# A change to a kernel

A Trainium2 kernel in raw Bass. Each change is traced through the code before it is run; then its result is given, and at the end why.

## The inputs

From the reference program:

~~~python
D_MODEL = 1024
BATCH = 1
SEQ = 512
DEPTH = 1
CHUNK = 64
QBLOCK = 128
A_HEADS = 8
A_HEAD_DIM = 64
A_WIDTH = A_HEADS * A_HEAD_DIM
KV_RANK = 128
IDX_HEADS = 8
IDX_DIM = 64
IDX_TOPK_MAX = 256
IDX_W_SCALE = (IDX_HEADS ** -0.5) * (IDX_DIM ** -0.5)
ATTN_SCALE = A_HEAD_DIM ** -0.5
NUM_BUCKETS = 32
MAX_DISTANCE = 128
B_HEADS = 4
B_KEY_DIM = 128
B_VAL_DIM = 128
B_WIDTH = B_HEADS * B_VAL_DIM
B_FDIM = B_HEADS * B_KEY_DIM
COL_AQ = A_WIDTH
COL_CKV = KV_RANK
COL_IQ = IDX_HEADS * IDX_DIM
COL_IK = IDX_DIM
COL_IW = IDX_HEADS
COL_HQ = B_FDIM
COL_HF = B_FDIM
COL_HI = B_WIDTH
COL_HG = B_WIDTH
IN_WIDTH = COL_AQ + COL_CKV + COL_IQ + COL_IK + COL_IW + COL_HQ + COL_HF + COL_HI + COL_HG
N_EXPERTS = 64
TOP_K = 8
N_GROUPS = 8
TOPK_GROUPS = 4
EXPERT_DIM = 256
SHARED_DIM = 256
ROUTED_SCALE = 2.5
MOE_BLOCK = 512
DEEPNORM_ALPHA = (2 * DEPTH) ** 0.25
DEEPNORM_BETA = (8 * DEPTH) ** -0.25
kernel_name = "hybrid_dsa_hgrn2_moe_deepnorm_adaln"
def setup_inputs(seed: int = 0) -> dict:
    key = jax.random.key(seed)
    ks = jax.random.split(key, 26)
    L, D = DEPTH, D_MODEL
    nrm = jax.random.normal
    f32 = jnp.float32
    return {
        "x": nrm(ks[0], (BATCH, SEQ, D), f32),
        "c": nrm(ks[1], (BATCH, D), f32),
        "w_ada": nrm(ks[2], (L, D, 6 * D), f32) * (0.1 * D ** -0.5),
        "b_ada": nrm(ks[3], (L, 6 * D), f32) * 0.02,
        "w_in": nrm(ks[4], (L, D, IN_WIDTH), f32) * D ** -0.5,
        "kv_norm_g": 1.0 + 0.02 * nrm(ks[5], (L, KV_RANK), f32),
        "w_uk": nrm(ks[6], (L, A_HEADS, A_HEAD_DIM, KV_RANK), f32) * KV_RANK ** -0.5,
        "w_uv": nrm(ks[7], (L, A_HEADS, KV_RANK, A_HEAD_DIM), f32) * (DEEPNORM_BETA * KV_RANK ** -0.5),
        "rel_bias": nrm(ks[8], (NUM_BUCKETS, A_HEADS), f32) * 0.5,
        "hgrn_lb": nrm(ks[9], (L, B_FDIM), f32),
        "gnorm_g": 1.0 + 0.02 * nrm(ks[10], (L, B_VAL_DIM), f32),
        "w_out": nrm(ks[11], (L, D, D), f32) * (DEEPNORM_BETA * D ** -0.5),
        "ln1_g": 1.0 + 0.02 * nrm(ks[12], (L, D), f32),
        "ln1_b": 0.02 * nrm(ks[13], (L, D), f32),
        "w_router": nrm(ks[14], (L, D, N_EXPERTS), f32) * D ** -0.5,
        "router_bias": 0.01 * nrm(ks[15], (L, N_EXPERTS), f32),
        "w_gate": nrm(ks[16], (L, N_EXPERTS, D, EXPERT_DIM), f32) * D ** -0.5,
        "w_up": nrm(ks[17], (L, N_EXPERTS, D, EXPERT_DIM), f32) * D ** -0.5,
        "w_down": nrm(ks[18], (L, N_EXPERTS, EXPERT_DIM, D), f32) * (DEEPNORM_BETA * EXPERT_DIM ** -0.5),
        "ws_gate": nrm(ks[19], (L, D, SHARED_DIM), f32) * D ** -0.5,
        "ws_up": nrm(ks[20], (L, D, SHARED_DIM), f32) * D ** -0.5,
        "ws_down": nrm(ks[21], (L, SHARED_DIM, D), f32) * (DEEPNORM_BETA * SHARED_DIM ** -0.5),
        "ln2_g": 1.0 + 0.02 * nrm(ks[22], (L, D), f32),
        "ln2_b": 0.02 * nrm(ks[23], (L, D), f32),
    }
def setup_inputs(seed=0):
    import zlib
    import numpy as np
    out = dict(_drawn_inputs(seed))
    spreads = {}
    factors = {'kv_norm_g': 5.013, 'gnorm_g': 2.901, 'ln2_g': 2.823, 'ln2_b': 2.909}
    for name, (base, spread) in spreads.items():
        noise = np.random.default_rng([zlib.crc32(name.encode()), seed]).standard_normal(out[name].shape)
        drawn = base * np.exp(spread * noise) if base else spread * noise
        out[name] = __import__('jax').numpy.asarray(drawn.astype(out[name].dtype))
    for name, factor in factors.items():
        out[name] = (out[name] * factor).astype(out[name].dtype)
    return out
~~~

## The kernel

This version passes the check below. Parts that the changes do not touch are left out, as marked.

~~~python
from contextlib import ExitStack
import concourse.bass as bass
import numpy as np
from concourse import mybir
F32 = mybir.dt.float32
BF16 = mybir.dt.bfloat16
I32 = mybir.dt.int32
ALU = mybir.AluOpType
ACT = mybir.ActivationFunctionType
AX_X = mybir.AxisListType.X
P = 128
T, D = 512, 1024
NT = T // P
KD = D // P
HA, DA, R = 8, 64, 128
TOPK = 128
HB, DK = 4, 128
NE, ED, NG, TG, EK = 64, 256, 8, 4, 8
KF = ED // P
ALPHA = 2.0 ** 0.25
ATTN_SCALE = DA ** -0.5
IDX_SCALE = (8 ** -0.5) * (64 ** -0.5)
ROUTED_SCALE = 2.5
NEG = -1.0e30
FILL = -3.0e38
TAKEN = -3.4e38
RING = 4
W = 512
NBIAS = 640
LEVELS = [64, 32, 16, 8, 4, 2, 1]
MAXPASS = NT
UNROLL = 4
OOB = 4096
def level_masks():
    s, t = np.arange(P)[:, None], np.arange(P)[None, :]
    out = [(s // (2 * m) == t // (2 * m)) & (s % (2 * m) < m) & (t % (2 * m) >= m) for m in LEVELS]
    return np.stack(out + [s == t], 1).astype(np.uint8).reshape(P, -1)
def bucket_onehot():
    starts = [8, 12, 16, 23, 32, 46, 64, 91]
    out = np.zeros((32, NBIAS), np.float32)
    for m in range(NBIAS):
        rel = m - (T - 1)
        n = abs(rel)
        b = n if n < 8 else 7 + sum(n >= x for x in starts)
        out[b + (16 if rel > 0 else 0), m] = 1.0
    return out
def build(nc, x, c, w_ada, b_ada, w_in, kv_norm_g, w_uk, w_uv, rel_bias, hgrn_lb, gnorm_g, w_out,
          ln1_g, ln1_b, w_router, router_bias, w_gate, w_up, w_down, ws_gate, ws_up, ws_down,
          ln2_g, ln2_b, out):
    x_t = x[0].rearrange("(t p) d -> p t d", p=P)
# ... lines 51 to 56 left out
    vbias_d = nc.dram_tensor("bias_by_position", (HA, P, NBIAS), F32).ap()
    u2_d = nc.dram_tensor("u2_rows", (T, D), F32).ap()
    y_d = nc.dram_tensor("expert_rows", (T * EK + P, D), F32).ap()
    with ExitStack() as ctx:
        def sb(name, shape, dt=F32, at=ctx):
            return at.enter_context(nc.sbuf_tensor(name, shape, dt))
        def sem(name):
            return ctx.enter_context(nc.semaphore(name))
        ps = [ctx.enter_context(nc.psum_tensor(f"ps{i}", [P, 512], F32)) for i in range(8)]
# ... lines 66 to 105 left out
        relb = sb("relb", [32, HA], at=trunk)
        ccol = sb("ccol", [P, 2, KD], at=trunk)
        bcol = sb("bcol", [P, 2, KD], at=trunk)
        mcol = sb("mcol", [P, 2, KD], at=trunk)
        small = sb("small", [P, 192], at=trunk)
        onehot = prob[0:32].rearrange("p a n -> p (a n)")[:, 0:NBIAS]
        vb = oT[0:HA].rearrange("p a n -> p (a n)")[:, 0:NBIAS]
        xin = big1
        scores = big1
        b_log, ke = big1[:, 0:2, :].rearrange("p a n -> p (a n)"), big1[:, 2:4, :].rearrange("p a n -> p (a n)")
# ... lines 116 to 121 left out
        PT = big1[:].rearrange("p a (h n) -> p a h n", n=P)
        yaT = iqT
        r1, u2 = big1[:, 0:2, :], big1[:, 2:4, :]
        trunk.close()
        wx = sb("wx", [P, UNROLL, 6, D])
        acc = sb("acc", [P, NT, D])
        xg = sb("xg", [P, 2, D])
        xT = sb("xT", [P, 2, KD, P])
        yb_ = sb("yrow", [P, 2, D])
        hs = sb("hs", [P, 2, ED])
        hT = sb("hT", [P, 2, KF, P])
        sel1 = sb("sel1", [P, 2, NT, P], BF16)
        gates = sb("gates", [P, NT, NE])
        akey = sb("akey", [P, NT, NE])
        posr = sb("posr", [P, NT, MAXPASS * NE + 8])
        idxf = sb("idxf", [P, 2])
        idx = sb("idx", [P, 4], I32)
        slot8 = sb("slot8", [P, NT, EK])
        slot8i = sb("slot8i", [P, NT * EK], I32)
        gate8 = sb("gate8", [P, NT * EK])
        rt = sb("rt", [P, 6, NT * NE])
        grp = sb("grp", [P, NT * 8 * 12])
        maskb = sb("maskb", [P, NT, NE], BF16)
        nit = sb("nit", [1, 2], I32)
        u2T = wx[:, 1, 0:4, :].rearrange("p a (b n) -> p (a b) n", n=T)
        const_ready = sem("const_ready")
        small_loaded = sem("small_loaded")
        x_loaded = sem("x_loaded")
        ring_full = [sem(f"ring_full{i}") for i in range(RING)]
        ada_used = sem("ada_used")
        z_used = sem("z_used")
        acc_ready = sem("acc_ready")
        cols_summed = sem("cols_summed")
        cols_ready = sem("cols_ready")
        xt_done = sem("xt_done")
        ut_ready = sem("ut_ready")
        z_done = sem("z_done")
        z_evac = sem("z_evac")
        rel_done = sem("rel_done")
        rel_relu = sem("rel_relu")
        rel_used = sem("rel_used")
        sel_ready = sem("sel_ready")
        ckv_ready = sem("ckv_ready")
        ckv_var = sem("ckv_var")
# ... lines 166 to 222 left out
            def __init__(self, eng, own):
                self.eng, self.own, self.n = eng, own, 0
            def __call__(self, ins):
                ins.then_inc(self.own, 1)
                self.n += 1
            def wait(self):
                self.eng.wait_ge(self.own, self.n)
# ... lines 230 to 241 left out
        def unit_full(eng, n):
            eng.wait_ge(ring_full[n % RING], full_at[n])
        def unit_free(eng, n):
            eng.wait_ge(ada_used if units[n][0] == "ada" else z_used, used_before[n])
        zs = list(range(17 + 12))
        block_cols = [0, 128, 384, 768]
        NSMALL = 13
        NSTEP = NT * HA + 4
# ... lines 250 to 280 left out
        y2_done = sem("y2_done")
        y2_act = sem("y2_act")
        y2_dve = sem("y2_dve")
# ... lines 284 to 287 left out
        gathered = [sem(f"gathered{i}") for i in range(2)]
        xt2_done = sem("xt2_done")
        xt2_act = sem("xt2_act")
        xt2_dve = sem("xt2_dve")
        w_full = [sem(f"w_full{i}") for i in range(UNROLL)]
        y_stored = sem("y_stored")
# ... lines 294 to 306 left out
        VIRT = NT
        def slot_weights(s):
            w = wx[:, s, :, :].rearrange("p a n -> p (a n)")
            return (w[:, 0:2048].rearrange("p (j n) -> p j n", j=KD), w[:, 2048:4096].rearrange("p (j n) -> p j n", j=KD),
                    w[:, 4096:6144].rearrange("p (j n) -> p j n", j=KF))
        def flat_weights(s):
            w = wx[:, s, :, :].rearrange("p a n -> p (a n)")
            return w[:, 0:2048], w[:, 2048:4096], w[:, 4096:6144]
        def steps(eng):
            eng.wait_ge(route_ready, 1)
            return eng.value_load(nit[0:1, 0:1], min_val=NE, max_val=MAXPASS * NE)
        def sync_tail(sp):
# ... lines 319 to 322 left out
            def load(s, e):
                for dst, src in zip(flat_weights(s), (wg_v, wu_v, wd_v)):
                    sp.dma_start(dst, src[e] if isinstance(e, int) else src[bass.ds(e, 1)].rearrange("o p n -> (o p) n"))\
                        .then_inc(w_full[s], 16)
            load(0, 0)
            for t in range(NT):
# ... lines 329 to 334 left out
            load(3, 3)
            sp.wait_ge(y2_done, VIRT)
            load(1, 1)
            load(2, 2)
            n_steps = steps(sp)
            def store(u, row, waits, stored):
                sp.wait_ge(y_stored, stored)
                sp.wait_ge(y2_act, waits)
                sp.wait_ge(y2_dve, waits)
                sp.dma_start(y_d[bass.ds(row, P), :], yb_[:, u % 2, :]).then_inc(y_stored, 16)
            def first_row(col):
                return sp.value_load(base_i[0:1, bass.ds(col, 1)], min_val=0, max_val=T * EK)
            n16 = sp.snap(n_steps * 16)
            with sp.Fori(0, n_steps - UNROLL, UNROLL) as i:
                i16 = sp.snap(i * 16)
                for u in range(UNROLL):
# ... lines 351 to 353 left out
                    e = sp.snap((i + (UNROLL + u)) % NE)
                    sp.wait_ge(y2_done, done)
                    load(u, e)
                    store(u, row, done, stored)
# ... lines 358 to 367 left out
        def pool_tail(pool):
# ... lines 369 to 383 left out
            pool.memset(xg[:, 1, :], 0.0).then_inc(xg_zero, 1)
            pool.memset(posr[:, :, MAXPASS * NE:], -1.0e6).then_inc(xg_zero, 1)
            pool.memset(yb_[:, 0, 0:1], 0.0).then_inc(y_stored, 32)
            pool.memset(yb_[:, 1, 0:1], 0.0).then_inc(y_stored, 32)
            for t in range(2):
                pool.wait_ge(u2_stored[t], 32)
            pool.wait_ge(xg_zero, 3)
            def gather(col, buf, bound=T - 1):
                pool.indirect_dma_start(out=xg[:, buf, :], out_offset=None, in_=u2_d[:, :],
                                        in_offset=bass.IndirectOffsetOnAxis(ap=idx[:, col:col + 1], axis=0),
                                        bounds_check=bound, oob_is_err=False).then_inc(gathered[buf], 16)
            for k in range(2):
                pool.wait_ge(idx_ready, k + 1)
# ... lines 397 to 400 left out
            with pool.Fori(0, n_steps, UNROLL) as i:
                for u in range(UNROLL):
                    pool.wait_ge(idx_ready, i + (u + 3))
                    pool.reg_add(last, zero, T - 1)
                    gather((u + 2) % 4, u % 2, last)
            pool.wait_ge(y_stored, 16 * n_steps + 64)
            for b_ in range(2):
                pool.wait_ge(gathered[b_], 8 * n_steps + 16)
            for s in range(UNROLL):
                pool.wait_ge(w_full[s], 12 * n_steps)
            pool.reg_add(last, zero, T * EK - 1)
            for t in range(NT):
                if t >= 2:
                    pool.wait_ge(yg_used, t - 1)
                for k in range(EK):
                    pool.indirect_dma_start(out=yg[t % 2][:, k, :], out_offset=None, in_=y_d[0:T * EK, :],
                                            in_offset=bass.IndirectOffsetOnAxis(ap=slot8i[:, t * EK + k:t * EK + k + 1], axis=0),
                                            bounds_check=last, oob_is_err=False).then_inc(yg_loaded[t % 2], 16)
        def act_tail(act):
            act.wait_ge(rout_done, 1)
            act.activation(rt[:, 0, :], ps[6][:, 0:NT * NE], ACT.Exp, scale=-1.0).then_inc(rout_exp, 1)
            def silu_gate(n, u):
                act.wait_ge(gu_done, n + 1)
                if not isinstance(n, int) or n >= 2:
                    act.wait_ge(ht_done, n - 1)
                act.activation(hs[:, u % 2, :], ps[u % 2][:, 0:ED], ACT.Silu).then_inc(silu_ready, 1)
            def turned(n, u):
                act.wait_ge(ht_done, n + 1)
                if not isinstance(n, int) or n >= 2:
                    act.wait_ge(y2_done, n - 1)
                act.activation(hT[:, u % 2, :, :], ps[4][:, 0:ED].rearrange("p (j n) -> p j n", n=P),
                               ACT.Copy).then_inc(ht_ready, 1)
            def rows_half(col_wait):
                act.wait_ge(xt2_done, col_wait)
            for t in range(NT):
                silu_gate(t, t)
                turned(t, t)
                act.wait_ge(y2_done, t + 1)
                act.wait_ge(u2_stored[0], 32)
                act.wait_ge(u2_stored[1], 32)
                act.activation(acc[:, t, 0:512], ps[6][:], ACT.Copy).then_inc(y2_act, 1)
            act.wait_ge(xt2_done, 1)
            act.activation(xT[:, 0, 0:4, :], ps[2][:].rearrange("p (j n) -> p j n", n=P), ACT.Copy).then_inc(xt2_act, 1)
            n_steps = steps(act)
            with act.Fori(0, n_steps, UNROLL) as i:
                for u in range(UNROLL):
                    silu_gate(i + (VIRT + u), u)
                    act.wait_ge(xt2_done, i + (u + 2))
                    act.activation(xT[:, (u + 1) % 2, 0:4, :], ps[2][:].rearrange("p (j n) -> p j n", n=P),
                                   ACT.Copy).then_inc(xt2_act, 1)
                    turned(i + (VIRT + u), u)
                    act.wait_ge(y2_done, i + (VIRT + u + 1))
                    act.wait_ge(y_stored, 16 * i + (16 * u + 48))
                    act.activation(yb_[:, u % 2, 0:512], ps[6][:], ACT.Copy).then_inc(y2_act, 1)
            for t in range(NT):
                act.wait_ge(r_ready, NT + t + 1)
                act.activation(stat[:, 33:34], stat[:, 32:33], ACT.Sqrt).then_inc(r_std, 1)
        def pe_tail(pe):
            pe.wait_ge(u2t_ready, 2 * NT)
            for t in range(NT):
                for j in range(KD):
                    mm = pe.matmul(ps[6][:, t * NE:(t + 1) * NE], u2T[:, j, t * P:(t + 1) * P], wr[:, j, :],
                                   start=(j == 0), stop=(j == KD - 1))
            mm.then_inc(rout_done, 1)
            def gate_up(n, u, s, lhs):
                if not isinstance(n, int) or n >= 2:
                    pe.wait_ge(h_ready, n - 1)
                for k, w in enumerate(slot_weights(s)[0:2]):
                    for j in range(KD):
                        mm = pe.matmul(ps[u % 2][:, k * ED:(k + 1) * ED], lhs(j), w[:, j, :],
                                       start=(j == 0), stop=(j == KD - 1))
                mm.then_inc(gu_done, 1)
            def turn_h(n, u):
                pe.wait_ge(h_ready, n + 1)
                if not isinstance(n, int) or n >= 1:
                    pe.wait_ge(ht_ready, n)
                for j in range(KF):
                    mm = pe.transpose(ps[4][:, j * P:(j + 1) * P], hs[:, u % 2, j::KF], ident[:])
                mm.then_inc(ht_done, 1)
            def down(n, u, s):
                pe.wait_ge(ht_ready, n + 1)
                if not isinstance(n, int) or n >= 1:
                    pe.wait_ge(y2_act, n)
                    pe.wait_ge(y2_dve, n)
                w = slot_weights(s)[2]
                for half in range(2):
                    for j in range(KF):
                        mm = pe.matmul(ps[6 + half][:], hT[:, u % 2, j, :], w[:, j, half * 512:half * 512 + 512],
                                       start=(j == 0), stop=(j == KF - 1))
                mm.then_inc(y2_done, 1)
            def places():
                pe.wait_ge(mask_ready, 1)
                for t in range(NT):
                    for q in range(t):
                        pe.matmul(ps[2][:, t * NE:(t + 1) * NE], onesb[:], maskb[:, q, :], start=(q == 0), stop=False)
                    pe.matmul(ps[2][:, t * NE:(t + 1) * NE], trib[:], maskb[:, t, :], start=(t == 0), stop=True)
                for t in range(NT):
                    mm = pe.matmul(ps[3][:, 0:NE], onesb[:], maskb[:, t, :], start=(t == 0), stop=(t == NT - 1))
                mm.then_inc(pos_done, 1)
            pe.wait_ge(shared_loaded, 48)
            pe.wait_ge(rout_exp, 1)
            for t in range(NT):
                gate_up(t, t, 2, lambda j: u2T[:, j, t * P:(t + 1) * P])
                if t == 3:
                    places()
                turn_h(t, t)
                down(t, t, 2)
            def tokens_of(n, k):
                pe.wait_ge(hot_ready, n + 1)
                if not isinstance(n, int) or n >= 1:
                    pe.wait_ge(idx_ready, n)
                for t in range(NT):
                    pe.matmul(ps[5][:, 0:1], sel1[:, k % 2, t, :], tok_hi[:, t:t + 1], start=(t == 0), stop=False)
                    mm = pe.matmul(ps[5][:, 0:1], sel1[:, k % 2, t, :], tok_lo[:], start=False, stop=(t == NT - 1))
                mm.then_inc(idx_done, 1)
            def turn_rows(buf):
                for k in range(2):
                    for j in range(4):
                        mm = pe.transpose(ps[2 + k][:, j * P:(j + 1) * P], xg[:, buf, 4 * k + j::KD], ident[:])
                mm.then_inc(xt2_done, 1)
            tokens_of(0, 0)
            tokens_of(1, 1)
            pe.wait_ge(gathered[0], 16)
            turn_rows(0)
            n_steps = steps(pe)
            with pe.Fori(0, n_steps, UNROLL) as i:
                for u in range(UNROLL):
                    pe.wait_ge(w_full[u], 12 * i + 48)
                    pe.wait_ge(xt2_act, i + (u + 1))
                    pe.wait_ge(xt2_dve, i + (u + 1))
                    gate_up(i + (VIRT + u), u, u, lambda j: xT[:, u % 2, j, :])
                    pe.wait_ge(gathered[(u + 1) % 2], 8 * i + 16 * ((u + 1) // 2 + 1))
                    turn_rows((u + 1) % 2)
                    turn_h(i + (VIRT + u), u)
                    tokens_of(i + (u + 2), u)
                    down(i + (VIRT + u), u, u)
        def dve_tail(dve, step):
            sc, sel, gs, m_, tmp, tmp2 = (rt[:, k, :] for k in range(6))
            G = NT * NG
            def seq(ins):
                step(ins)
                step.wait()
            dve.wait_ge(rout_exp, 1)
            dve.wait_ge(tri8_ready, 2)
            seq(dve.tensor_scalar(sc, sc, 1.0, None, ALU.add))
            seq(dve.reciprocal(sc, sc))
            seq(dve.tensor_tensor(sel.rearrange("p (t e) -> p t e", e=NE), sc.rearrange("p (t e) -> p t e", e=NE),
                                  rbias[:].unsqueeze(1).broadcast_to([P, NT, NE]), ALU.add))
            for g in range(G):
                step(dve.max(grp[:, 8 * g:8 * g + 8], sel[:, 8 * g:8 * g + 8]))
            step.wait()
# ... lines 552 to 554 left out
            this = g4.unsqueeze(3).broadcast_to([P, NT, NG, NG])
            sq = lambda a: a.rearrange("p (t g h) -> p t g h", g=NG, h=NG)
            step(dve.tensor_tensor(sq(tmp), other, this, ALU.is_gt))
            seq(dve.tensor_tensor(sq(tmp2), other, this, ALU.is_equal))
# ... lines 559 to 563 left out
            seq(dve.tensor_scalar(gs[:, 3 * G:4 * G], gs[:, 2 * G:3 * G], -1.0, -FILL, ALU.add, ALU.mult))
            grouped = lambda a: a.rearrange("p (g e) -> p g e", e=8)
            seq(dve.tensor_tensor(grouped(sel), grouped(sel), gs[:, 2 * G:3 * G].unsqueeze(2).broadcast_to([P, G, 8]), ALU.mult))
            seq(dve.tensor_tensor(grouped(sel), grouped(sel), gs[:, 3 * G:4 * G].unsqueeze(2).broadcast_to([P, G, 8]), ALU.add))
# ... lines 568 to 615 left out
            def output_slots():
                for t in range(NT):
                    seq(dve.max(slot8[:, t, :], akey[:, t, :]))
                    seq(dve.tensor_scalar(slot8i[:, t * EK:(t + 1) * EK], slot8[:, t, :], -1.0, None, ALU.add))
                    hit = rt[:, 4:6, :].rearrange("p a n -> p (a n)").rearrange("p (k e) -> p k e", e=NE)
                    seq(dve.tensor_tensor(hit, akey[:, t, :].unsqueeze(1).broadcast_to([P, EK, NE]),
                                          slot8[:, t, :].unsqueeze(2).broadcast_to([P, EK, NE]), ALU.is_equal))
                    seq(dve.tensor_tensor(hit, hit, gates[:, t, :].unsqueeze(1).broadcast_to([P, EK, NE]), ALU.mult))
                    seq(dve.tensor_reduce(gate8[:, t * EK:(t + 1) * EK], hit, AX_X, ALU.add))
            def gate_times_up(n, u):
                dve.wait_ge(silu_ready, n + 1)
                dve.tensor_tensor(hs[:, u % 2, :], hs[:, u % 2, :], ps[u % 2][:, ED:2 * ED], ALU.mult).then_inc(h_ready, 1)
            for t in range(NT):
                gate_times_up(t, t)
                if t == 3:
                    places()
                dve.wait_ge(y2_done, t + 1)
                dve.wait_ge(u2_stored[0], 32)
                dve.wait_ge(u2_stored[1], 32)
                dve.tensor_copy(acc[:, t, 512:1024], ps[7][:]).then_inc(y2_dve, 1)
            output_slots()
            def one_hots(n, col, k):
                if not isinstance(n, int) or n >= 2:
                    dve.wait_ge(idx_done, n - 1)
                dve.tensor_tensor(sel1[:, k % 2, :, :], slot_row[:].unsqueeze(1).broadcast_to([P, NT, P]),
                                  col.broadcast_to([P, NT, P]), ALU.is_equal).then_inc(hot_ready, 1)
            def indices(n, k):
                dve.wait_ge(idx_done, n + 1)
                dve.tensor_scalar(idx[:, k % 4:k % 4 + 1], ps[5][:, 0:1], float(OOB), None, ALU.add).then_inc(idx_ready, 1)
            for k in range(2):
                one_hots(k, posr[:, :, k:k + 1], k)
                indices(k, k)
            dve.wait_ge(xt2_done, 1)
            dve.tensor_copy(xT[:, 0, 4:8, :], ps[3][:].rearrange("p (j n) -> p j n", n=P)).then_inc(xt2_dve, 1)
            n_steps = steps(dve)
            with dve.Fori(0, n_steps, UNROLL) as i:
                for u in range(UNROLL):
                    gate_times_up(i + (VIRT + u), u)
                    one_hots(i + (u + 2), posr[:, :, bass.ds(i + (u + 2), 1)], u)
                    dve.wait_ge(xt2_done, i + (u + 2))
                    dve.tensor_copy(xT[:, (u + 1) % 2, 4:8, :],
                                    ps[3][:].rearrange("p (j n) -> p j n", n=P)).then_inc(xt2_dve, 1)
                    indices(i + (u + 2), u + 2)
                    dve.wait_ge(y2_done, i + (VIRT + u + 1))
                    dve.wait_ge(y_stored, 16 * i + (16 * u + 48))
                    dve.tensor_copy(yb_[:, u % 2, 512:1024], ps[7][:]).then_inc(y2_dve, 1)
            dve.wait_ge(ln_loaded, 64)
            for t in range(NT):
                dve.wait_ge(yg_loaded[t % 2], 16 * EK * (t // 2 + 1))
                for k in range(EK):
                    ins = dve.scalar_tensor_tensor(out=acc[:, t, :], in0=yg[t % 2][:, k, :],
                                                   scalar=gate8[:, t * EK + k:t * EK + k + 1], in1=acc[:, t, :],
                                                   op0=ALU.mult, op1=ALU.add)
                    if k < EK - 1:
                        seq(ins)
                    else:
                        ins.then_inc(yg_used, 1)
                dve.wait_ge(yg_used, t + 1)
                seq(dve.tensor_tensor(acc[:, t, :], acc[:, t, :], mods[:, 3, :], ALU.mult))
                layernorm(dve, step, acc[:, t, :], x1[:, t, :], NT + t, row_out)
        block = ctx.enter_context(nc.Block())
        @block.sync
        def _(sp):
            sp.dma_start(xin[:], x_t).then_inc(x_loaded, 16)
            for n, (kind, parts) in enumerate(units):
                if n >= RING:
                    unit_free(sp, n - RING)
                src = {"ada": ada_v, "z": win_v, "out": wout_v}[kind]
                for at, col, w in parts:
                    sp.dma_start(ring[:, n % RING, :, at:at + w], src[:, :, col:col + w]).then_inc(ring_full[n % RING], 16)
                if n == ADA1 - 1:
                    sp.wait_ge(vb_ready, 1)
                    sp.dma_start(vbias_d, vb.unsqueeze(1).broadcast_to([HA, P, NBIAS])).then_inc(vb_stored, 16)
            sync_tail(sp)
        @block.gpsimd
        def _(pool):
            step = Steps(pool, p_seq)
            step(pool.memset(ident[:], 0.0))
            step(pool.memset(onesb[:], 1.0))
            pool.memset(ones[:], 1.0).then_inc(const_ready, 1)
            step.wait()
            pool.affine_select(out=ident[:], in_=ident[:], compare_op=ALU.not_equal, fill=1.0, base=0,
                               pattern=[[-1, P]], channel_multiplier=1).then_inc(const_ready, 1)
            pool.affine_select(out=trib[:], in_=onesb[:], compare_op=ALU.is_gt, fill=0.0, base=0,
                               pattern=[[1, P]], channel_multiplier=-1).then_inc(const_ready, 1)
            pool.wait_ge(const_ready, 2)
            pool.tensor_copy(identb[:], ident[:]).then_inc(const_ready, 1)
            pool.iota(slot_row[:], pattern=[[1, P]], base=0, channel_multiplier=0,
                      allow_small_or_imprecise_dtypes=True).then_inc(const_ready, 1)
            pool.iota(tok_hi[:], pattern=[[P, NT]], base=-OOB, channel_multiplier=0,
                      allow_small_or_imprecise_dtypes=True).then_inc(const_ready, 1)
            pool.iota(tok_lo[:], pattern=[[0, 1]], base=0, channel_multiplier=1,
                      allow_small_or_imprecise_dtypes=True).then_inc(const_ready, 1)
            pool.wait_ge(rel_done, 24)
            pool.memset(at_, 0.0).then_inc(at_zero, 1)
            pool_tail(pool)
        NCONST = 7
        @block.scalar
        def _(act):
            step = Steps(act, a_seq)
            def small_load(dst, src):
                act.dma_start(dst, src).then_inc(small_loaded, 16)
            small_load(ccol[:, 0, :], c[0].rearrange("(p j) -> p j", j=KD))
            small_load(bcol[:], b_ada[0, 0:2 * D].rearrange("(m p j) -> p m j", m=2, j=KD))
            small_load(kvg[:], kv_norm_g[0:1, :].broadcast_to([P, R]))
            small_load(gng[:], gnorm_g[0:1, :].broadcast_to([P, DK]))
            small_load(relb[:], rel_bias)
            small_load(onehot, onehot_d)
            small_load(wuk[:], w_uk[0].rearrange("(m a) e r -> (a e) m r", a=2))
            small_load(wuv[:], w_uv[0].rearrange("h r e -> r h e"))
            small_load(rbias[:], router_bias[0:1, :].broadcast_to([P, NE]))
            small_load(wr[:], w_router[0].rearrange("(p j) e -> p j e", j=KD))
            small_load(lmask[:].rearrange("p a n -> p (a n)"), masks_d)
            act.wait_ge(small_loaded, 16 * 11)
            act.activation(ccol[:, 1, :], ccol[:, 0, :], ACT.Silu).then_inc(cols_ready, 1)
            act.wait_ge(cols_ready, 3)
            for j in range(KD):
                act.wait_ge(xt_done, j + 1)
                act.activation(uT[:, j, :], ps[j % 4][:], ACT.Identity, scale=mcol[:, 1, j:j + 1],
                               bias=mcol[:, 0, j:j + 1]).then_inc(ut_ready, 1)
            zc = [0]
            def evac(dst, func=ACT.Identity, src=None, scale=1.0):
                n = zc[0]
                act.wait_ge(z_done, n + 1)
                act.activation(dst, ps[n % 4][:] if src is None else src(ps[n % 4]), func, scale=scale).then_inc(z_evac, 1)
                zc[0] += 1
            for m in range(4):
                evac(iqT[:, m, :])
            evac(ikT[:])
            for t in range(NT):
                act.wait_ge(z_done, zc[0] + 1)
                act.activation(iw[:, t, :], ps[zc[0] % 4][:, 0:8], ACT.Copy, scale=IDX_SCALE)
                evac(ckv[:, t, :], src=lambda b: b[:, 8:8 + R])
            n = 0
            for b in (3, 2, 1):
# ... lines 751 to 759 left out
            for h in range(HB):
                evac(qT[:, h * T:(h + 1) * T], ACT.Silu)
            for t in range(NT):
                evac(vg[:, t, 0, :])
            for t in range(NT):
                evac(vg[:, t, 1, :], ACT.Silu)
            for m in range(4):
                evac(aqT[:, m, :])
            act.wait_ge(vb_done, 2)
            act.activation(vb[:, 0:512], ps[6][0:HA, :], ACT.Copy)
            act.activation(vb[:, 512:NBIAS], ps[7][0:HA, 0:128], ACT.Copy).then_inc(vb_ready, 1)
            act.wait_ge(ckv_var, 1)
            act.activation(small[:, 8:12], small[:, 4:8], ACT.Sqrt).then_inc(ckv_std, 1)
            act.wait_ge(ct_done, 1)
            act.activation(cT[:], ps[4][:], ACT.Copy).then_inc(ct_ready, 1)
            act.wait_ge(lf_dve, 1)
            act.wait_ge(z_evac, zc[0])
# ... lines 777 to 792 left out
            for c_ in range(NT - 1):
                act.wait_ge(ket_done, c_ + 1)
                act.activation(ke_tok[:, c_, :], ps[c_][:], ACT.Copy).then_inc(ket_ready, 1)
            for c_ in range(NT):
                act.wait_ge(o_done, c_ + 1)
# ... lines 798 to 803 left out
                act.activation(ybT[:, :, c_ * P:(c_ + 1) * P], ps[c_ % 2][:].rearrange("p (h n) -> p h n", n=P),
                               ACT.Copy).then_inc(ybt_ready, 1)
            act.wait_ge(vb_stored, 16)
            act.dma_start(biasT, bass.AP(tensor=vbias_d.tensor, offset=vbias_d.offset + P - 1,
                                         ap=[[NBIAS - 1, P], [P * NBIAS, HA], [1, 512]])).then_inc(bias_loaded, 16)
            for m in range(4):
                act.dma_start(mods[:, m, :], b_ada[0:1, (2 + m) * D:(3 + m) * D].broadcast_to([P, D])).then_inc(brow_loaded, 16)
            act.dma_start(x1, x_t).then_inc(xre_loaded, 16)
            for h in range(HA):
                act.wait_ge(ql_done, h + 1)
                act.activation(q_lat[:, h, :], ps[h % 4][:], ACT.Copy, scale=ATTN_SCALE).then_inc(ql_ready, 1)
            act.wait_ge(ql_done, HA)
            act.dma_start(lnrow[:, 0, :], ln1_g[0:1, :].broadcast_to([P, D])).then_inc(ln_loaded, 16)
            act.dma_start(lnrow[:, 1, :], ln1_b[0:1, :].broadcast_to([P, D])).then_inc(ln_loaded, 16)
            for s in range(NSTEP):
# ... lines 819 to 828 left out
                if 0 <= s - 1 < NT * HA:
# ... lines 830 to 834 left out
                    act.activation(PT[:, 0:b + 1, h, :],
                                   ps[2 + n % 2][:, 0:P * (b + 1)].rearrange("p (k n) -> p k n", n=P),
                                   ACT.Copy).then_inc(pt_ready, 1)
                if s >= 2 and (s - 2) % 4 == 3 and s - 2 < NT * HA:
                    g = (s - 2) // 4
                    act.wait_ge(ot_done, g + 1)
                    if g >= 2:
                        act.wait_ge(y_done, g - 1)
                    act.activation(oT[:, g % 2, :], ps[4 + g % 2][:], ACT.Copy).then_inc(ot_ready, 1)
                if s >= 4 and (s - 4) % 8 == 7 and s - 4 < NT * HA:
                    b = (s - 4) // 8
                    act.wait_ge(yat_done, b + 1)
                    act.activation(yaT[:, :, b * P:(b + 1) * P], ps[7][:].rearrange("p (k n) -> p k n", n=P),
                                   ACT.Copy).then_inc(yat_ready, 1)
            for t in range(NT):
                act.wait_ge(r_ready, t + 1)
                act.activation(stat[:, 33:34], stat[:, 32:33], ACT.Sqrt).then_inc(r_std, 1)
                for k in range(2):
# ... lines 853 to 855 left out
                    act.activation(u2T[:, 4 * k:4 * k + 4, t * P:(t + 1) * P],
                                   ps[4 + k][:].rearrange("p (j n) -> p j n", n=P), ACT.Copy).then_inc(u2t_ready, 1)
            act_tail(act)
        @block.tensor
        def _(pe):
            pe.wait_ge(const_ready, NCONST)
            pe.wait_ge(x_loaded, 16)
            def x_chunk(j):
                if j >= 4:
                    pe.wait_ge(ut_ready, j - 3)
                for t in range(NT):
                    mm = pe.transpose(ps[j % 4][:, t * P:(t + 1) * P], xin[:, t, j::KD], ident[:])
                mm.then_inc(xt_done, 1)
# ... lines 869 to 879 left out
            def z_bank():
                n = zc[0]
                zc[0] += 1
                if n < 4:
                    pe.wait_ge(ut_ready, KD)
                else:
                    pe.wait_ge(z_evac, n - 3)
                return ps[n % 4]
            def feature_tile(unit, col):
                bank = z_bank()
                for j in range(KD):
                    mm = pe.matmul(bank[:], ring[:, unit % RING, j, col:col + P], uT[:, j, :],
                                   start=(j == 0), stop=(j == KD - 1))
                mm.then_inc(z_done, 1)
            def token_tile(unit, t, col, w):
                bank = z_bank()
                for j in range(KD):
                    mm = pe.matmul(bank[:, 0:w], uT[:, j, t * P:(t + 1) * P], ring[:, unit % RING, j, col:col + w],
                                   start=(j == 0), stop=(j == KD - 1))
                mm.then_inc(z_done, 1)
            def unit_done():
                pe.matmul(ps[6][:, 0:1], ident[:], ones[:, 0:1], start=True, stop=True).then_inc(z_used, 1)
# ... lines 902 to 919 left out
                    n += 1
            for unit in (Z0 + 2, Z0 + 3):
                unit_full(pe, unit)
                for m in range(4):
                    feature_tile(unit, m * P)
                unit_done()
            for unit in (Z0 + 4, Z0 + 5):
                unit_full(pe, unit)
                for t in range(NT):
                    token_tile(unit, t, 0, W)
                unit_done()
            unit_full(pe, Z0 + 6)
            for m in range(4):
                feature_tile(Z0 + 6, m * P)
            unit_done()
            pe.wait_ge(small_loaded, 16 * 11)
            pe.matmul(ps[6][0:HA, 0:512], relb[:], onehot[:, 0:512], start=True, stop=True).then_inc(vb_done, 1)
            pe.matmul(ps[7][0:HA, 0:128], relb[:], onehot[:, 512:NBIAS], start=True, stop=True).then_inc(vb_done, 1)
            pe.wait_ge(ckv_ready, NT)
            for t in range(NT):
                mm = pe.transpose(ps[4][:, t * P:(t + 1) * P], ckv[:, t, :], ident[:])
            mm.then_inc(ct_done, 1)
            pe.wait_ge(z_evac, zc[0])
            for L in range(1 + len(LEVELS)):
                if L == 0:
                    pe.wait_ge(lf_dve, 3)
                    k_, q_ = kT, qT
                else:
                    pe.wait_ge(qk_ready, L)
                    k_, q_ = ke, qe
                if L == 1:
# ... lines 951 to 967 left out
            def to_features(c_):
                pe.wait_ge(o_norm, c_ + 1)
                if c_ < 2:
                    pe.wait_ge(ket_ready, c_ + 1)
                else:
                    pe.wait_ge(ybt_ready, c_ - 1)
                for h in range(HB):
                    mm = pe.transpose(ps[c_ % 2][:, h * P:(h + 1) * P], adaacc[:, 1, h * P:(h + 1) * P], ident[:])
                mm.then_inc(ybt_done, 1)
# ... lines 977 to 1061 left out
            def project(t):
                if t >= 2:
                    pe.wait_ge(r_read, t - 1)
                for half in range(2):
                    for j in range(KD):
                        src = yaT if j < 4 else ybT
                        mm = pe.matmul(ps[2 * (t % 2) + half][:], src[:, j % 4, t * P:(t + 1) * P],
                                       ring[:, (OUT0 + half) % RING, j, :], start=(j == 0), stop=(j == KD - 1))
                mm.then_inc(wo_done, 1)
            def turn_u2(t):
                pe.wait_ge(u2_ready, t + 1)
                for k in range(2):
                    if t >= 1:
                        pe.wait_ge(u2t_ready, 2 * t - 1 + k)
                    for j in range(4):
                        mm = pe.transpose(ps[4 + k][:, j * P:(j + 1) * P], u2[:, t % 2, 4 * k + j::KD], ident[:])
                    mm.then_inc(u2t_done, 1)
# ... lines 1079 to 1091 left out
        def _(dve):
            step = Steps(dve, v_seq)
            def ada_unit(n, j, dst):
                if j == 0:
                    unit_full(dve, n)
                    ins = dve.tensor_scalar(dst, ring[:, n % RING, 0, :], ccol[:, 1, 0:1], None, ALU.mult)
                else:
                    step.wait()
                    ins = dve.scalar_tensor_tensor(out=dst, in0=ring[:, n % RING, j, :], scalar=ccol[:, 1, j:j + 1],
                                                   in1=dst, op0=ALU.mult, op1=ALU.add)
                if j == KD - 1:
                    ins.then_inc(ada_used, 1)
                else:
                    step(ins)
            dve.wait_ge(cols_ready, 1)
            for n in range(4):
                for j in range(KD):
                    ada_unit(n, j, big2[:, n // 2, (n % 2) * W:(n % 2) * W + W])
            dve.wait_ge(cols_summed, 1)
            dve.tensor_tensor(mcol[:, 0, :], ps[7][:, 0:KD], bcol[:, 0, :], ALU.add).then_inc(cols_ready, 1)
            dve.scalar_tensor_tensor(out=mcol[:, 1, :], in0=ps[7][:, KD:2 * KD], scalar=1.0, in1=bcol[:, 1, :],
                                     op0=ALU.add, op1=ALU.add).then_inc(cols_ready, 1)
            dve.wait_ge(z_evac, 9)
            for t in range(NT):
                step(dve.tensor_tensor_reduce(adaacc[:, 0, t * R:(t + 1) * R], ckv[:, t, :], ckv[:, t, :], 1.0 / R, 0.0, ALU.mult,
                                              ALU.add, small[:, t:t + 1]))
            step.wait()
            dve.tensor_scalar(small[:, 4:8], small[:, 0:4], 1e-6, None, ALU.add).then_inc(ckv_var, 1)
            n = 0
            for b in (3, 2, 1):
                w = P * (b + 1)
                sc = scores[:, b, 0:w]
                for h in range(8):
                    dve.wait_ge(rel_relu, n + 1)
                    if h == 0:
                        dve.tensor_scalar(sc, work[:, n % 2, 0:w], iw[:, b, 0:1], None, ALU.mult).then_inc(rel_used, 1)
                    else:
                        dve.wait_ge(rel_used, n)
                        dve.scalar_tensor_tensor(out=sc, in0=work[:, n % 2, 0:w], scalar=iw[:, b, h:h + 1], in1=sc,
# ... lines 1131 to 1170 left out
            def merge(L):
                li = len(LEVELS) if L == 0 else L - 1
                for h in range(HB):
                    dve.wait_ge(att_done, 4 * L + h + 1)
                    dve.copy_predicated(at_[:, h * 512:(h + 1) * 512].rearrange("p (c n) -> p c n", n=P),
                                        lmask[:, li, :].unsqueeze(1).broadcast_to([P, NT, P]),
                                        ps[4 * (L % 2) + h][:].rearrange("p (c n) -> p c n", n=P)).then_inc(att_used, 1)
# ... lines 1178 to 1291 left out
def kernel(**inputs):
# ... lines 1293 to 1300 left out
    for name in names:
        a = _np.ascontiguousarray(inputs[name])
        arrays[f"in_{name}"] = a
        args.append(nc.dram_tensor(f"in_{name}", a.shape, mybir.dt.from_np(a.dtype), kind="ExternalInput").ap())
    out = nc.dram_tensor("out_0", (1, T, D), F32, kind="ExternalOutput").ap()
# ... lines 1306 to 1310 left out
~~~

## The check

Each version is built for the chip and then run in the instruction-level simulator with its race detector on. The run must end, and the outputs must be finite and agree with the reference within bounds. A version can fail by a data race, a semaphore race, a deadlock, NaN or inf, wrong values, a read of memory that it has not written, or a refusal by the build. The simulator fills memory that was never written with NaN and refuses most reads of bytes that still belong to an earlier tile. The race detector takes semaphore waits and drains, with what follows from them, as order. Queue order serves between TensorE's matmuls and transposes, except in the row-tile case below; on another engine it does not order a compute instruction's write after an earlier compute instruction's read, whatever the distance. It also counts as data races, when nothing orders them, two engines on one PSUM bank and 32-partition quadrant, reads included; two matmuls from different row tiles of one tiling mode into one bank and quadrant; and two Pool instructions in which different Q7 cores both read or both write the same 16 partitions, the cores being counted from each operand's start partition. A wait on an engine's compute instruction covers its earlier compute instructions. Most reads of SBUF or PSUM bytes last written under another tensor's name are refused, padding included.

## Change 1, to the kernel above

~~~diff
--- before.py
+++ after.py
@@ -147,6 +147,7 @@
         const_ready = sem("const_ready")
         small_loaded = sem("small_loaded")
         x_loaded = sem("x_loaded")
+        c_loaded = sem("c_loaded")
         ring_full = [sem(f"ring_full{i}") for i in range(RING)]
         ada_used = sem("ada_used")
         z_used = sem("z_used")
@@ -442,16 +443,24 @@
             act.wait_ge(xt2_done, 1)
             act.activation(xT[:, 0, 0:4, :], ps[2][:].rearrange("p (j n) -> p j n", n=P), ACT.Copy).then_inc(xt2_act, 1)
             n_steps = steps(act)
-            with act.Fori(0, n_steps, UNROLL) as i:
+            def rows_out(i, u):
+                act.wait_ge(y2_done, i + (VIRT + u + 1))
+                act.wait_ge(y_stored, 16 * i + (16 * u + 48))
+                act.activation(yb_[:, u % 2, 0:512], ps[6][:], ACT.Copy).then_inc(y2_act, 1)
+            def expert(i, u):
+                silu_gate(i + (VIRT + u), u)
+                act.wait_ge(xt2_done, i + (u + 2))
+                act.activation(xT[:, (u + 1) % 2, 0:4, :], ps[2][:].rearrange("p (j n) -> p j n", n=P),
+                               ACT.Copy).then_inc(xt2_act, 1)
+                if not isinstance(i, int) or u >= 1:
+                    rows_out(i, u - 1)
+                turned(i + (VIRT + u), u)
+            for u in range(UNROLL):
+                expert(0, u)
+            with act.Fori(UNROLL, n_steps, UNROLL) as i:
                 for u in range(UNROLL):
-                    silu_gate(i + (VIRT + u), u)
-                    act.wait_ge(xt2_done, i + (u + 2))
-                    act.activation(xT[:, (u + 1) % 2, 0:4, :], ps[2][:].rearrange("p (j n) -> p j n", n=P),
-                                   ACT.Copy).then_inc(xt2_act, 1)
-                    turned(i + (VIRT + u), u)
-                    act.wait_ge(y2_done, i + (VIRT + u + 1))
-                    act.wait_ge(y_stored, 16 * i + (16 * u + 48))
-                    act.activation(yb_[:, u % 2, 0:512], ps[6][:], ACT.Copy).then_inc(y2_act, 1)
+                    expert(i, u)
+            rows_out(n_steps, -1)
             for t in range(NT):
                 act.wait_ge(r_ready, NT + t + 1)
                 act.activation(stat[:, 33:34], stat[:, 32:33], ACT.Sqrt).then_inc(r_std, 1)
@@ -523,17 +532,23 @@
             pe.wait_ge(gathered[0], 16)
             turn_rows(0)
             n_steps = steps(pe)
-            with pe.Fori(0, n_steps, UNROLL) as i:
+            def expert(i, u):
+                pe.wait_ge(w_full[u], 12 * i + 48)
+                pe.wait_ge(xt2_act, i + (u + 1))
+                pe.wait_ge(xt2_dve, i + (u + 1))
+                gate_up(i + (VIRT + u), u, u, lambda j: xT[:, u % 2, j, :])
+                tokens_of(i + (u + 2), u)
+                pe.wait_ge(gathered[(u + 1) % 2], 8 * i + 16 * ((u + 1) // 2 + 1))
+                turn_rows((u + 1) % 2)
+                if not isinstance(i, int) or u >= 1:
+                    down(i + (VIRT + u - 1), u - 1, (u - 1) % UNROLL)
+                turn_h(i + (VIRT + u), u)
+            for u in range(UNROLL):
+                expert(0, u)
+            with pe.Fori(UNROLL, n_steps, UNROLL) as i:
                 for u in range(UNROLL):
-                    pe.wait_ge(w_full[u], 12 * i + 48)
-                    pe.wait_ge(xt2_act, i + (u + 1))
-                    pe.wait_ge(xt2_dve, i + (u + 1))
-                    gate_up(i + (VIRT + u), u, u, lambda j: xT[:, u % 2, j, :])
-                    pe.wait_ge(gathered[(u + 1) % 2], 8 * i + 16 * ((u + 1) // 2 + 1))
-                    turn_rows((u + 1) % 2)
-                    turn_h(i + (VIRT + u), u)
-                    tokens_of(i + (u + 2), u)
-                    down(i + (VIRT + u), u, u)
+                    expert(i, u)
+            down(n_steps + (VIRT - 1), UNROLL - 1, UNROLL - 1)
         def dve_tail(dve, step):
             sc, sel, gs, m_, tmp, tmp2 = (rt[:, k, :] for k in range(6))
             G = NT * NG
@@ -648,17 +663,26 @@
             dve.wait_ge(xt2_done, 1)
             dve.tensor_copy(xT[:, 0, 4:8, :], ps[3][:].rearrange("p (j n) -> p j n", n=P)).then_inc(xt2_dve, 1)
             n_steps = steps(dve)
-            with dve.Fori(0, n_steps, UNROLL) as i:
+            def rows_out(i, u):
+                dve.wait_ge(y2_done, i + (VIRT + u + 1))
+                dve.wait_ge(y_stored, 16 * i + (16 * u + 48))
+                dve.tensor_copy(yb_[:, u % 2, 512:1024], ps[7][:]).then_inc(y2_dve, 1)
+            def expert(i, u):
+                col = slice(u + 2, u + 3) if isinstance(i, int) else bass.ds(i + (u + 2), 1)
+                one_hots(i + (u + 2), posr[:, :, col], u)
+                gate_times_up(i + (VIRT + u), u)
+                indices(i + (u + 2), u + 2)
+                dve.wait_ge(xt2_done, i + (u + 2))
+                dve.tensor_copy(xT[:, (u + 1) % 2, 4:8, :],
+                                ps[3][:].rearrange("p (j n) -> p j n", n=P)).then_inc(xt2_dve, 1)
+                if not isinstance(i, int) or u >= 1:
+                    rows_out(i, u - 1)
+            for u in range(UNROLL):
+                expert(0, u)
+            with dve.Fori(UNROLL, n_steps, UNROLL) as i:
                 for u in range(UNROLL):
-                    gate_times_up(i + (VIRT + u), u)
-                    one_hots(i + (u + 2), posr[:, :, bass.ds(i + (u + 2), 1)], u)
-                    dve.wait_ge(xt2_done, i + (u + 2))
-                    dve.tensor_copy(xT[:, (u + 1) % 2, 4:8, :],
-                                    ps[3][:].rearrange("p (j n) -> p j n", n=P)).then_inc(xt2_dve, 1)
-                    indices(i + (u + 2), u + 2)
-                    dve.wait_ge(y2_done, i + (VIRT + u + 1))
-                    dve.wait_ge(y_stored, 16 * i + (16 * u + 48))
-                    dve.tensor_copy(yb_[:, u % 2, 512:1024], ps[7][:]).then_inc(y2_dve, 1)
+                    expert(i, u)
+            rows_out(n_steps, -1)
             dve.wait_ge(ln_loaded, 64)
             for t in range(NT):
                 dve.wait_ge(yg_loaded[t % 2], 16 * EK * (t // 2 + 1))
@@ -676,8 +700,9 @@
         block = ctx.enter_context(nc.Block())
         @block.sync
         def _(sp):
-            sp.dma_start(xin[:], x_t).then_inc(x_loaded, 16)
             for n, (kind, parts) in enumerate(units):
+                if n == RING:
+                    sp.dma_start(xin[:], x_t).then_inc(x_loaded, 16)
                 if n >= RING:
                     unit_free(sp, n - RING)
                 src = {"ada": ada_v, "z": win_v, "out": wout_v}[kind]
@@ -715,8 +740,11 @@
             step = Steps(act, a_seq)
             def small_load(dst, src):
                 act.dma_start(dst, src).then_inc(small_loaded, 16)
-            small_load(ccol[:, 0, :], c[0].rearrange("(p j) -> p j", j=KD))
+            act.dma_start(ccol[:, 0, :], c[0].rearrange("(p j) -> p j", j=KD)).then_inc(c_loaded, 16)
+            act.wait_ge(c_loaded, 16)
+            act.activation(ccol[:, 1, :], ccol[:, 0, :], ACT.Silu).then_inc(cols_ready, 1)
             small_load(bcol[:], b_ada[0, 0:2 * D].rearrange("(m p j) -> p m j", m=2, j=KD))
+            act.wait_ge(ring_full[1], 16)
             small_load(kvg[:], kv_norm_g[0:1, :].broadcast_to([P, R]))
             small_load(gng[:], gnorm_g[0:1, :].broadcast_to([P, DK]))
             small_load(relb[:], rel_bias)
@@ -726,8 +754,6 @@
             small_load(rbias[:], router_bias[0:1, :].broadcast_to([P, NE]))
             small_load(wr[:], w_router[0].rearrange("(p j) e -> p j e", j=KD))
             small_load(lmask[:].rearrange("p a n -> p (a n)"), masks_d)
-            act.wait_ge(small_loaded, 16 * 11)
-            act.activation(ccol[:, 1, :], ccol[:, 0, :], ACT.Silu).then_inc(cols_ready, 1)
             act.wait_ge(cols_ready, 3)
             for j in range(KD):
                 act.wait_ge(xt_done, j + 1)
@@ -932,7 +958,7 @@
             for m in range(4):
                 feature_tile(Z0 + 6, m * P)
             unit_done()
-            pe.wait_ge(small_loaded, 16 * 11)
+            pe.wait_ge(small_loaded, 16 * 10)
             pe.matmul(ps[6][0:HA, 0:512], relb[:], onehot[:, 0:512], start=True, stop=True).then_inc(vb_done, 1)
             pe.matmul(ps[7][0:HA, 0:128], relb[:], onehot[:, 512:NBIAS], start=True, stop=True).then_inc(vb_done, 1)
             pe.wait_ge(ckv_ready, NT)
~~~

### Trace

1. Hunks in order.
 - New semaphore `c_loaded`.
 - `act_tail`: the loop body becomes `expert(i, u)`. `rows_out` is delayed by one step, the first four trips are peeled, and a last `rows_out(n_steps, -1)` follows. It touches ps[0], ps[1], ps[2], ps[4], ps[6], `hs`, `hT`, `xT`, `yb_`, and `silu_ready`, `ht_ready`, `y2_act`, `xt2_act`.
 - `pe_tail`: same peel. `down` moves one step later and `tokens_of` goes before `turn_rows`. It touches ps[0..7] and `sel1`.
 - `dve_tail`: same peel. `one_hots` goes first, `indices` goes before the `xt2_done` wait, and `rows_out` is delayed.
 - SP: the `xin` load is issued at n == RING.
 - ACT prologue: `ccol` is loaded on `c_loaded` and Silu'd at once. `bcol` is loaded next, then comes a wait on `ring_full[1]`, then nine more loads. The wait for `small_loaded` 16*11 is removed.
 - PE: `small_loaded` becomes 16*10.

2. Count of `small_load` calls after the change: bcol, kvg, gng, relb, onehot, wuk, wuv, rbias, wr, lmask. That is ten, so 160 is the exact total and PE's `16 * 10` means all have landed.

3. Tail, PE order at step n = i+VIRT+u: gate_up(n), tokens, turn_rows, down(n-1), turn_h(n). ACT order: silu(n), xT copy, rows_out(n-1), turned(n). Can these two lock each other? down(n-1) waits `ht_ready` n, given by turned(n-1) in ACT's previous step. rows_out(n-1) waits `y2_done` n, given by down(n-1). turned(n) waits `ht_done` n+1, given by turn_h(n), which waits only `h_ready` n+1 and `ht_ready` n. No cycle forms.

4. First trip, i=0, u=0 (n=4): down is skipped, since VIRT step 3 has run. turn_h(4) waits `ht_ready` 4, from turned(3,3). At u=1 down(4,0,0) waits `ht_ready` 5 and `y2_act` 4, both met. In the loop at i=4, u=0: down(7,-1,3) uses `hT[:, -1 % 2]` = buffer 1 and weight slot 3, which is right for step 7. Last: down(n_steps+3, 3, 3) gives `y2_done` n_steps+4, and `rows_out(n_steps, -1)` waits for exactly n_steps+4.

5. `y_stored` in rows_out(i, u-1): 16i + 16(u-1) + 48. At (4,-1) this is 96, and the old body at i=0, u=3 gave 96. At the end it is 16·n_steps+32, again the old last value. SP stores step n before it loads the slot after it; rows_out(n) needs gate_up(n+1), whose weights were loaded earlier, so one step of delay does not starve it. The exact `done` and `stored` values are left out.

6. Reuse of `hs` and the banks. silu(n) waits `ht_done` n-1, so turn_h(n-2) has read that half. gate_up(n) waits `h_ready` n-1, so gate_times_up(n-2) has finished with ps[u%2]. turned(n) waits `y2_done` n-1, covering down(n-2), the last reader of that `hT` half.

7. Moving `indices` removes its old precedence by `xt2_done` i+u+2. Does Pool's gather into `xg[:, u % 2]` still follow its last reader? Pool waits `idx_ready` i+u+3, given by indices(i+u+2). Before that DVE has passed `xt2_done` i+u+1, from the previous step (or `xt2_done` 1 before the peel). turn_rows of row i+u is increment i+u+1. At i=0, u=0: the gather into buffer 0 follows `xt2_done` 1, the read of buffer 0. Ordered.
 The `idx` column (u+2)%4 was last used by the gather of row i+u-2, already consumed. Ordered too.

8. `tokens_of` before `turn_rows`: it waits `hot_ready` i+u+3, now the first DVE action of the step, and `idx_ready` i+u+2 from the previous step. one_hots waits `idx_done` i+u+1, tokens of row i+u, which used the same `sel1` half. gate_times_up comes between and needs silu(n), hence gate_up(n), which precedes tokens on PE. No cycle.

9. The new `act.wait_ge(ring_full[1], 16)`: can different increments meet it? Unit 1's load is the first on that semaphore, and unit 5 is issued only after `unit_free(sp, 1)` on `ada_used`. DVE raises that after `unit_full` of unit 1. If unit 1 is one 512-column part, 16 is its load alone. Closed on that reading; the `units` list is left out.

10. The `xin` move: the load now sits after units 0..3 and before `unit_free(sp, 0)`. PE waits `x_loaded` 16 as before, and nothing that frees unit 0 depends on x, since the ada units need only `cols_ready` 1 and ring fills. No lock.

11. The removed `act.wait_ge(small_loaded, 16 * 11)` stood in front of the first `cols_ready` increment, so every waiter on `cols_ready` 1 inherited that all small loads had landed. Which readers used that?
 - `relb`, `onehot` on PE: own wait at 160.
 - `lmask` in merge: behind `att_done`, which PE issues after its 160 wait.
 - `ckv_std` follows ACT's `vb_done` 2, so it too is behind the 160 wait; the read of `kvg` is in left-out lines.
 - `wuk`, `wuv`, `wr`, `rbias`: used later still.
 - `ccol`: Silu follows `c_loaded` 16, and DVE's reads of `ccol[:, 1, ...]` follow `cols_ready` 1.
 - `bcol`: taken next; the read of `gng` is in left-out lines.

12. `bcol` is written by `small_load(bcol[:], ...)`, incrementing `small_loaded` only. It is read by `dve.tensor_tensor(mcol[:, 0, :], ps[7][:, 0:KD], bcol[:, 0, :], ALU.add)` and by the `scalar_tensor_tensor` with `in1=bcol[:, 1, :]`. DVE's waits ahead of them are `cols_ready` 1, the `unit_full` waits of units 0..3, own-step waits, and `cols_summed` 1. `cols_ready` 1 comes from a Silu on ACT issued before the `bcol` DMA is even started. The ring semaphores count SP's weight DMAs.

13. Could another printed wait carry it? ACT's wait on `ring_full[1]` comes after the issue of the `bcol` DMA, and no DVE wait descends from ACT past that point. Nor would issue order serve: the Trainium skill's DMA page says the completion semaphore is the ordering an author has, since nothing orders DMAs across the engines. `cols_summed` comes from PE in left-out lines whose printed predecessors are `const_ready` and `x_loaded`; no small-load wait is printed before it. An unchanged wait there for 16*11 could never be met by ten loads, and the old code needed none. So the `bcol` write and DVE's reads have no order between them.

14. Weighing. The tail re-pipelining closes on its counts. The first fault met is in the prologue: the `bcol` DMA write against the two `mcol` reads on DVE, unordered on every schedule. In time the small load would probably land well before four ada units are reduced, so values might look right, but the race detector goes by semaphores. Doubt remains only in the left-out PE lines ahead of `cols_summed`. The forecast is a data race on `bcol`.

Verdict before the run: it fails with a data race (chance of passing: 8 in 100).

### Result

The version failed with a data race.

~~~text
RaceCondition: Single-core race (core 0)
READ(bcol) without proper synchronization with prior op WRITE(bcol) that updates small_loaded to 16, but this READ only waited on small_loaded >= 0. The prior op is SDMA packets on HWDGE queue of Activation (qActDynamicHW) engines 0,1,2,3,4,5,6,7,8,9,10,11,12,13,14,15 (#1 on engine 0).
Prior Instruction I-570 : ACT DMACopy out=[dt.float32@bcol_set:[[16, 128], [8, 2], [1, 8]]] in=[dt.float32@in_b_ada_set:[[8, 128], [1024, 2], [1, 8]]] queue=qActDynamicHW mode=Copy oob_is_err=True cce_op=AluOpType.bypass single_packet=False ant_dge_precooked=True  update:S[small_loaded]+=16
Current Instruction I-3064 : DVE TensorTensor wait:S[cols_summed]>=1 out=[dt.float32@mcol_set:[[16, 128], [1, 8]]] in=[dt.float32@ps7_set:[[512, 128], [1, 8]], dt.float32@bcol_set:[[16, 128], [1, 8]]] op=AluOpType.add  update:S[cols_ready]++1
~~~

## Trying a fix

Steps 12 and 13 found this fault: the Activation queue's DMA I-570 writes `bcol` and raises only `small_loaded`, while DVE's I-3064 reads it behind `cols_summed` 1 with `small_loaded` counted as 0. DVE needs all ten loads counted, 160, since a partial count could come from other loads.

~~~diff
--- before.py
+++ after.py
@@ -1135,4 +1135,5 @@
                     ada_unit(n, j, big2[:, n // 2, (n % 2) * W:(n % 2) * W + W])
             dve.wait_ge(cols_summed, 1)
+            dve.wait_ge(small_loaded, 16 * 10)
             dve.tensor_tensor(mcol[:, 0, :], ps[7][:, 0:KD], bcol[:, 0, :], ALU.add).then_inc(cols_ready, 1)
             dve.scalar_tensor_tensor(out=mcol[:, 1, :], in0=ps[7][:, KD:2 * KD], scalar=1.0, in1=bcol[:, 1, :],
~~~

At 160 every small load, `bcol` included, has landed, and both `mcol` operations follow the wait. ACT's `cols_ready` 3 then inherits it too. No cycle arises: the loads wait only for `c_loaded` and unit 1's ring load, which DVE consumes before this point. The early Silu and the staggered loads stay. The remaining risk is a fault later in the re-pipelined tail or in left-out lines; the printed counts there close, so a pass is likely. Chance of passing: 88 in 100.

The patched version passed the check.

The run confirms that the wait orders `bcol` before the `mcol` reads and that the added wait does not hang; the patched version was not run on a chip. The patch cures the fault. It orders more than the fault needs: DVE now waits also for nine loads that `mcol` does not need. Raising `c_loaded` to 32 with the `bcol` load, with DVE waiting on that and PE on `16 * 9`, would be narrower (not run).

## Why change 1 failed

The deciding rule is in the check's text: order comes from semaphore waits and drains, with what follows from them. Before the change, `act.wait_ge(small_loaded, 16 * 11)` stood ahead of the Silu that raises `cols_ready`, so DVE's wait for `cols_ready` 1 carried the landing of `bcol`.

The missing order is real on a chip too. Four ada units of 2 MiB each and 32 DVE instructions probably give the small load ample time, so whether stale bytes would ever be read is unclear (not run).

The trace in hindsight. Step 12 decided it, and step 11 had led there by listing what the removed wait of 176 had carried. Recounted: ten loads make 160, nine of them after the `ring_full[1]` wait; `y_stored` is 96 at (4, -1) and 16·n_steps+32 at the end; the last `y2_done` is n_steps+4. Step 1 says that the first four trips are peeled, but a trip of the loop covers `UNROLL` = 4 steps, so one trip of four steps is peeled. Step 4 treats it as one trip, and the verdict does not rest on it.

Step 13 rested on left-out PE lines before `cols_summed`; `small_loaded >= 0` in the message settles that they carry no such order. Step 9 assumed that unit 1 is one part, and step 5 left SP's `done` and `stored` open. The patched version's pass shows that the check accepts both, as well as the re-pipelined tail.

To carry over. When an early signal is moved ahead of a bulk wait on loads, or that wait is deleted, list every buffer those loads fill and find, for each reader, on the engine that issued the load as well as on another, a remaining wait or other order from which that load's landing follows; a partial count that could come from other loads does not serve. The small bias read by the first consumer is the one to check first.
